# A change to a kernel

A Trainium2 kernel in raw Bass. Each change is traced through the code before it is run; then its result is given, and at the end why.

## The inputs

From the reference program:

~~~python
D_MODEL = 1024
BATCH = 1
SEQ = 256
DEPTH = 1
DEC_BATCH = 8
DEC_SEQ = 4
PAST_LEN = 2048
PAGE_SIZE = 128
POOL_WINDOWS = (2, 4, 8, 16)
POOL_GROUPS = len(POOL_WINDOWS)
POOL_GROUP_DIM = 128
POOL_DIM = POOL_GROUPS * POOL_GROUP_DIM
POOL_BUF = max(POOL_WINDOWS) - 1
N_HEADS = 8
HEAD_DK = 128
HEAD_DV = 128
QK_DIM = N_HEADS * HEAD_DK
V_DIM = N_HEADS * HEAD_DV
CONV_WIDTH = 4
CONV_DIM = 2 * QK_DIM + V_DIM
DELTA_CHUNK = 64
N_GROUPS = 4
EXPERTS_PER_GROUP = 8
N_EXPERTS = N_GROUPS * EXPERTS_PER_GROUP
TOP_K = 2
D_EXPERT = 256
IN_DIM = POOL_DIM + CONV_DIM + 2 * N_HEADS + V_DIM + 2 * D_MODEL
SPLITS = [int(s) for s in np.cumsum([POOL_DIM, CONV_DIM, N_HEADS, N_HEADS, V_DIM, D_MODEL])]
EPS = 1e-6
kernel_name = 'hybrid_pool_gdn_hmoe_step'
_drawn_inputs = setup_inputs
def setup_inputs(seed: int = 0) -> dict:
    key = jax.random.key(seed)
    ks = jax.random.split(key, 28)
    f32 = jnp.float32
    L = DEPTH
    def nrm(k, shape, scale):
        return jax.random.normal(k, shape, f32) * scale
    dt = jax.random.uniform(ks[11], (L, N_HEADS), f32, 0.001, 0.1)
    return {
        'x_prompt': nrm(ks[0], (BATCH, SEQ, D_MODEL), 1.0),
        'x_sample': nrm(ks[1], (DEC_BATCH, DEC_SEQ, D_MODEL), 1.0),
        'cache_pool': nrm(ks[2], (L, DEC_BATCH, POOL_BUF, POOL_DIM), 1.0),
        'cache_conv': nrm(ks[3], (L, DEC_BATCH, CONV_WIDTH - 1, CONV_DIM), 1.0),
        'state_delta': nrm(ks[4], (L, DEC_BATCH, N_HEADS, HEAD_DK, HEAD_DV), 0.3),
        'norm1_w': 1.0 + nrm(ks[5], (L, D_MODEL), 0.02),
        'w_in': nrm(ks[6], (L, D_MODEL, IN_DIM), D_MODEL ** -0.5),
        'w_pool': nrm(ks[7], (L, POOL_GROUPS, POOL_GROUP_DIM, POOL_GROUP_DIM), POOL_GROUP_DIM ** -0.5),
        'pool_scale': 1.0 + nrm(ks[8], (L, POOL_DIM), 0.1),
        'w_conv': nrm(ks[9], (L, CONV_WIDTH, CONV_DIM), CONV_WIDTH ** -0.5),
        'a_log': jnp.log(jax.random.uniform(ks[10], (L, N_HEADS), f32, 1.0, 16.0)),
        'dt_bias': jnp.log(jnp.expm1(dt)),
        'o_norm_w': 1.0 + nrm(ks[12], (L, HEAD_DV), 0.02),
        'w_branch_pool': nrm(ks[13], (L, POOL_DIM, D_MODEL), POOL_DIM ** -0.5),
        'w_branch_delta': nrm(ks[14], (L, V_DIM, D_MODEL), V_DIM ** -0.5),
        'w_out': nrm(ks[15], (L, D_MODEL, D_MODEL), D_MODEL ** -0.5),
        'norm2_w': 1.0 + nrm(ks[16], (L, D_MODEL), 0.02),
        'w_router_group': nrm(ks[17], (L, D_MODEL, N_GROUPS), D_MODEL ** -0.5),
        'b_router_group': nrm(ks[18], (L, N_GROUPS), 0.01),
        'w_router_expert': nrm(ks[19], (L, D_MODEL, N_GROUPS, EXPERTS_PER_GROUP), D_MODEL ** -0.5),
        'b_router_expert': nrm(ks[20], (L, N_GROUPS, EXPERTS_PER_GROUP), 0.01),
        'w_gate': nrm(ks[21], (L, N_EXPERTS, D_MODEL, D_EXPERT), D_MODEL ** -0.5),
        'w_up': nrm(ks[22], (L, N_EXPERTS, D_MODEL, D_EXPERT), D_MODEL ** -0.5),
        'w_down': nrm(ks[23], (L, N_EXPERTS, D_EXPERT, D_MODEL), D_EXPERT ** -0.5),
        'final_norm_w': 1.0 + nrm(ks[24], (D_MODEL,), 0.02),
    }
def setup_inputs(seed=0):
    import zlib
    import numpy as np
    out = dict(_drawn_inputs(seed))
    spreads = {}
    factors = {'b_router_expert': 5.374, 'final_norm_w': 2.856}
    for name, (base, spread) in spreads.items():
        noise = np.random.default_rng([zlib.crc32(name.encode()), seed]).standard_normal(out[name].shape)
        drawn = base * np.exp(spread * noise) if base else spread * noise
        out[name] = __import__('jax').numpy.asarray(drawn.astype(out[name].dtype))
    for name, factor in factors.items():
        out[name] = (out[name] * factor).astype(out[name].dtype)
    return out
~~~

## The kernel

This version passes the check below. Parts that the changes do not touch are left out, as marked.

~~~python
from contextlib import ExitStack
import concourse.bass as bass
from concourse import mybir
F32 = mybir.dt.float32
I32 = mybir.dt.int32
U32 = mybir.dt.uint32
ALU = mybir.AluOpType
ACT = mybir.ActivationFunctionType
AX = mybir.AxisListType
P = 128
D = 1024
KD = D // P
TP = 256
BD, TD = 8, 4
TS = BD * TD
T = TP + TS
TILES = [P, P, TS]
NT = len(TILES)
H = 8
DK = 128
NG = 4
PBUF = 15
CW = 4
NQKV = 3 * H
POOL_C, QKV_C = 0, NG * P
AB_C = QKV_C + NQKV * P
Z_C = AB_C + 2 * H
GATE_C = Z_C + H * P
NE, NGR, EPG = 32, 4, 8
FE = 256
QE = 4
CAP = P // QE
# ... lines 33 to 39 stand in the diff
EPS = 1e-6
SLOT = 8 * 256
RA = 6
PROJ = ([QKV_C + P * c for c in range(NQKV)] + [POOL_C + P * g for g in range(NG)]
        + [Z_C + P * h for h in range(H)] + [GATE_C + P * m for m in range(2 * KD)])
N_V, N_POOL, N_Z, N_GATE, N_PROJ = 2 * H, NQKV, NQKV + NG, NQKV + NG + H, len(PROJ)
IN_ITEMS = N_PROJ // 2
BP_ITEMS, BD_ITEMS, WO_ITEMS = 2, 4, 4
A_ITEMS = IN_ITEMS + BP_ITEMS + BD_ITEMS + WO_ITEMS
FAST = range(1, NQKV // 2)
SQUARES_AT = (2, 4, 7, 8)
HT, HK = T // 2, KD // 2
P1, P6, P5, P7, P2, P3, P4 = range(1, 8)
SUM2, SUM4, SUM7, SUM5, SUM6 = range(1, 6)
SLOT_OF = [i % 4 if i < NQKV // 2 else i % RA for i in range(A_ITEMS)]
def loads_in(s, upto=A_ITEMS):
    return sum(1 for i in range(upto) if SLOT_OF[i] == s)
def sums_slot(i):
    return 4 + i % 2
def reader_ahead(i, s):
    users = [j for j in range(i) if SLOT_OF[j] == s or (j in FAST and sums_slot(j) == s)]
    return max(users, default=None)
# ... lines 62 to 75 left out
TILE, HALF = 32, P // 2
# ... lines 77 to 98 left out
ORDER = (2, 0, 1)
LOGIT_BANK, RANK_BANK = {2: 6, 0: 7, 1: 6}, {2: 6, 0: 7, 1: 7}
PIECES = [(0, 0), (1, 0), (0, 1), (1, 1), (2, None)]
NY = len(PIECES)
LAST_PIECES = [(t, c) for half in range(2) for c in (2 * half, 2 * half + 1) for t in range(2)] + [(2, None)]
LAST_BACK = (0, 1, 4, 7)
PEEL = 2
FIRST_TURNS, TURN = 1 + NT + 2 * NT, 2 * NT + 1 + NT
def hybrid_step(nc, x_prompt, x_sample, cache_pool, cache_conv, state_delta, norm1_w, w_in, w_pool,
# ... lines 108 to 123 left out
    with ExitStack() as ctx:
# ... lines 125 to 129 left out
        arena = sb("arena", [P, ARENA])
# ... lines 131 to 140 left out
        X = low.take(2 * H * P)
# ... lines 142 to 150 left out
        St = X[:, 2 * 4 * P:2 * H * P].rearrange("p (h v) -> p h v", h=H)
# ... lines 152 to 169 left out
        at = T * 9 + 4 * 32
# ... lines 171 to 196 left out
        ident, ones, triU = [arena[:, kept_at + P * i:kept_at + P * i + P] for i in range(3)]
# ... lines 198 to 213 left out
        zb = X.rearrange("p (g r n) -> p g r n", g=SET, r=2)
# ... lines 215 to 219 left out
        Xc, Yt = by_tile(X[:, 0:2 * H * TILE], TILE), by_tile(X[:, 6 * H * TILE:8 * H * TILE], TILE)
        half = by_tile(X[:, 2 * H * TILE:6 * H * TILE], HALF)
# ... lines 222 to 225 left out
        sc = sb("sc", [P, 768])
        scat = [0]
        def scal(*dims):
            n = 1
            for d in dims:
                n *= d
            v = sc[:, scat[0]:scat[0] + n]
            scat[0] += n
            assert scat[0] <= 768
            if len(dims) == 2:
                v = v.rearrange("p (a b) -> p a b", a=dims[0])
            return v
        ss1, rs1 = scal(NT), scal(NT)
        ab = scal(NT, 2 * H)
        beta, g_ = scal(NT, H), scal(NT, H)
        t1, t2, t3, t4 = scal(NT, H), scal(NT, H), scal(NT, H), scal(NT, H)
        Gc, Gl = scal(NT, H), scal(NT, H)
        rqk = scal(NT, 2 * H)
        rq, rk = rqk[:, :, 0:H], rqk[:, :, H:2 * H]
        brk, nber, kds, eGl = scal(NT, H), scal(NT, H), scal(NT, H), scal(NT, H)
        nGc = scal(NT, H)
        eGd = scal(H, BD)
        NQ = 7
        qsrc, q4 = scal(NQ * H).rearrange("p (n h) -> p n h", n=NQ), scal(NQ * 2).rearrange("p (n j) -> p n j", n=NQ)
        Gc4, rk4, rq4, beta4, nber4, kds4, qs4 = [q4[:, i, :] for i in range(NQ)]
        oss, orr = scal(NT, H), scal(NT, H)
        gbd = scal(H, BD)
        sb_small = sb("sb_small", [P, 64])
        dtb, alog = sb_small[:, 8:8 + H], sb_small[:, 16:16 + H]
        bmask, invc = sb_small[:, 24:24 + BD], sb_small[:, 32:48]
        U4 = sb("U4", [TS, TS])
        B4 = sb("B4", [TS, TS])
        S4 = sb("S4", [TS, TS])
        qk_at = base_b + KD * T
        b = Cut(qk_at)
        x2 = b.take(2 * D).rearrange("p (n d) -> p n d", n=2)
        x2s = b.take(D // 4)
        slots.append(b.take(SLOT))
        n2_room = b.take(SLOT)
        n2b, n2bs = n2_room[:, 0:D], n2_room[:, D:D + D // 4]
        assert b.at <= qk_at + NQKV * T
        slots.extend(b.take(SLOT) for _ in range(3))
        G = b.take(NT * P).rearrange("p (n s) -> p n s", n=NT)
        back = b.take(T)
        assert b.at <= work0 and len(slots) == N_SLOTS
        x2p = b.take(2 * D).rearrange("p (n k q) -> p n k q", n=2, k=KD)
        x2d = b.take(D // 4).rearrange("p (k q) -> p k q", k=KD)
# ... lines 273 to 278 stand in the diff
        slots.append(b.take(SLOT))
        slots.append(n2_room)
        slots.append(arena[:, base_b:base_b + SLOT])
        slots.append(b.take(SLOT))
        assert b.at <= kept_at, (b.at, kept_at)
        sg = arena[:, base_b + SLOT:base_b + SLOT + FE]
        assert base_b + SLOT + FE <= qk_at
        act_ = h2T.rearrange("p k t -> p (k t)")[:, SLOT:SLOT + FE]
        fnb, fnbs = slots[SPARES[1]][:, 0:D], slots[SPARES[1]][:, D:D + D // 4]
        fn_row = slots[SPARES[2]][0:1, 0:D]
        wr_room = sb("wr", [P, KD * RW])
        wr = wr_room[:, :].rearrange("p (k n) -> p k n", k=KD)
        rb_ = sb("rb_", [P, RW])
        late_room = sb("late_room", [P, NT * 264 + 3 * P])
        r = late_room[:, 0:NT * 264].rearrange("p (t n) -> p t n", t=NT)
        mi = sb("mi", [P, NT, 16], U32)
        e0 = sb("e0", [P, NE])
        over = sb("over", [P, ROUNDS])
        more_i = sb("more_i", [P, 1], I32)
        strU, column_no, same_tok = [late_room[:, NT * 264 + P * i:NT * 264 + P * i + P] for i in range(3)]
        Gw = [late_room[:, P * i:P * i + P] for i in (4, 5)] + [wr_room[:, 0:P]]
        second = [wr_room[:, P:2 * P], strU, triU]
        dn_home = (late_room[:, 0:D // 2], sc[:, 256:256 + D // 2])
        def dn(at, n):
            half = at * 2 // D
            return dn_home[half][:, at - D // 2 * half:at - D // 2 * half + n]
        kept = sb("kept", [P, 3 * 2 * NT])
        w12, cf, cc = [kept[:, 2 * NT * i:2 * NT * i + 2 * NT].rearrange("p (t k) -> p t k", t=NT) for i in range(3)]
        place = sb("place", [P, 1])
        homes = [Sd[:, 0], Sd[:, 1], rows_d, rbd_room, late_room[:, 0:BD * P]] + [stage[:, BD * P * i:BD * P * i + BD * P] for i in range(3)]
        state = [v if i < 2 else (v.rearrange("p r h i -> p (r h i)") if i == 2 else v).rearrange("p (b v) -> p b v", b=BD)
                 for i, v in enumerate(homes)]
        rcat = [0]
        def rcut(*dims):
            n = 1
            for d in dims:
                n *= d
            v = r[:, :, rcat[0]:rcat[0] + n]
            rcat[0] += n
            assert rcat[0] <= r.shape[2]
            return v.rearrange("p t (a b) -> p t a b", a=dims[0]) if len(dims) == 2 else v
        lg, mxg, mxe, pen = rcut(RW), rcut(8), rcut(8), rcut(NGR)
# ... lines 321 to 327 stand in the diff
        tail_mid = sb_small[:, 5:7]
        def last_place(t, c):
            return x2s if t == 2 else x2[:, t, 256 * c:256 * c + 256]
        class Sems(dict):
            def __missing__(self, n):
                self[n] = sem(n)
                return self[n]
        S = Sems()
        ring_in = [sem(f"ring_in{i}") for i in range(N_SLOTS + 1)] + [S["x_in1"], S["x_in2"], sem("ring_in_base"), S["sd_out"]]
        def item_read(i):
            if i < IN_ITEMS:
                return S["proj"], product(i, P4) if i in FAST else chunk(2 * i + 1)
            i -= IN_ITEMS
            if i < BP_ITEMS:
                return S["bp_pe"], 4 * (i + 1)
            i -= BP_ITEMS
            if i < BD_ITEMS:
                return S["bd_pe"], delta_product(i, P4)
            return S["wo_pe"], len(WO_STEPS)
        free = [0] * N_PROJ
        for n in range(N_PROJ):
            free[n] = (free[n - 1] if n else 0) + (1 if n // 2 in FAST else 2 if n < N_POOL else 3 if n < N_Z else 1)
# ... lines 350 to 353 left out
        def added(i, k):
            return NT + len((SUM2, SUM4, SUM7, SUM5, SUM6)) * FAST.index(i) + k
        def weights_summed(i, k):
            return 1 + 4 * FAST.index(i) + k
# ... lines 358 to 387 left out
        def _(sp):
# ... lines 389 to 393 left out
            def diagonal_blocks():
# ... lines 395 to 407 left out
                sp.dma_start(X[:, 0:2 * H * TILE], x_image).then_inc(S["diag"], 16)
# ... lines 409 to 443 left out
            for i in range(A_ITEMS):
# ... lines 445 to 474 left out
                if i == RA + 15:
                    sp.wait_ge(S["memsets"], 1)
                    sp.dma_start(x_image, X[:, 0:2 * H * TILE]).then_inc(S["diag"], 16)
# ... lines 478 to 487 left out
                if i in STORE_AT:
                    store_states(STORE_AT.index(i))
# ... lines 490 to 521 left out
            part_load(1, w_up, QE + 1, SPARES[1])
            sp.wait_ge(S["bd_dve"], KD + 1)
            part_load(1, w_down, QE, EARLY_DOWN)
            for e, s in enumerate(ODD_GATES):
                sp.wait_ge(S["wo_pe"], WO_STEPS.index((1, WO_SLOTS.index(s))) + 1)
                part_load(1, w_gate, QE + e, s)
            part_load(1, w_up, QE + 3, SPARES[3])
            sp.wait_ge(S["xp_pool"], len(WO_STEPS))
            part_load(1, w_up, QE + 2, SPARES[2])
            sp.wait_ge(S["lgt"], NT)
            part_load(1, w_up, QE, SPARES[0])
            def pair_loads(i, ahead):
                first, then = (i % (QUADS // 2)) * (2 * QE), (ahead % (QUADS // 2)) * (2 * QE)
                gates(2 * i + 2, then, 0)
                if isinstance(i, int) and i == 0:
                    downs(1, first + QE)
                    ups(2, then)
                    gates(3, then + QE, 1)
                else:
                    ups(2 * i + 1, first + QE)
                    downs(2 * i + 1, first + QE)
                    gates(2 * i + 3, then + QE, 1)
# ... lines 544 to 550 left out
            last = ((end - 1) % (QUADS // 2)) * (2 * QE) + QE
# ... lines 552 to 567 left out
        def _(pool):
            chain = [0]
            def link(ins):
                chain[0] += 1
                ins.then_inc(S["pool_chain"], 1)
                pool.wait_ge(S["pool_chain"], chain[0])
            def fill(view, parts, pattern, base, mult, op, keep=1.0, other=0.0):
                link(nc.gpsimd.memset(view, keep))
                link(nc.gpsimd.affine_select(out=view, in_=view, compare_op=op, fill=other, base=base,
                                             pattern=pattern, channel_multiplier=mult))
            link(nc.gpsimd.memset(ident, 1.0))
            link(nc.gpsimd.memset(ones, 1.0))
            nc.gpsimd.affine_select(out=ident, in_=ident, compare_op=ALU.is_equal, fill=0.0, base=0,
                                    pattern=[[1, P]], channel_multiplier=-1).then_inc(S["masks"], 1)
            fill(triU, P, [[1, P]], 0, -1, ALU.is_ge)
            fill(above, P, [[1, P]], 0, -1, ALU.is_ge, 0.0, NEVER)
            for u in (U4, B4, S4):
                link(nc.gpsimd.memset(u[:, :], 1.0))
                v = u[:, :].rearrange("p (b t) -> p b t", t=TD)
                link(nc.gpsimd.affine_select(out=v, in_=v, compare_op=ALU.is_ge, fill=0.0, base=0,
                                             pattern=[[-TD, BD], [0, TD]], channel_multiplier=1))
                link(nc.gpsimd.affine_select(out=v, in_=v, compare_op=ALU.is_ge, fill=0.0, base=TD - 1,
                                             pattern=[[TD, BD], [0, TD]], channel_multiplier=-1))
            for u, b0 in ((U4, 0), (S4, -1)):
                link(nc.gpsimd.affine_select(out=u[:, :], in_=u[:, :], compare_op=ALU.is_ge, fill=0.0, base=b0,
                                             pattern=[[1, TS]], channel_multiplier=-1))
            link(nc.gpsimd.memset(lower, 1.0))
            link(nc.gpsimd.memset(lower[:, TILE // 2:TILE], 0.0))
            for q in range(7, 0, -1):
                v = lower[:, 0:TILE // 2]
                link(nc.gpsimd.affine_select(out=v, in_=v, compare_op=ALU.is_ge, fill=float(q % 2 == 0), base=-16 * q,
                                             pattern=[[0, TILE // 2]], channel_multiplier=1))
            link(nc.gpsimd.memset(bmask, 1.0))
            link(nc.gpsimd.affine_select(out=bmask, in_=bmask, compare_op=ALU.is_ge, fill=0.0, base=0,
                                         pattern=[[-TD, BD]], channel_multiplier=1))
            link(nc.gpsimd.affine_select(out=bmask, in_=bmask, compare_op=ALU.is_ge, fill=0.0, base=TD - 1,
                                         pattern=[[TD, BD]], channel_multiplier=-1))
            link(nc.gpsimd.memset(one_of_32, 0.0))
            link(nc.gpsimd.affine_select(out=one_of_32, in_=one_of_32, compare_op=ALU.not_equal, fill=1.0, base=0,
                                         pattern=[[1, 4], [-1, 32]], channel_multiplier=0))
            link(nc.gpsimd.memset(eye4, 0.0))
            for q in range(P // TS):
                link(nc.gpsimd.affine_select(out=eye4, in_=eye4, compare_op=ALU.not_equal, fill=1.0, base=-TS * q,
                                             pattern=[[-1, TS]], channel_multiplier=1))
            link(nc.gpsimd.iota(invc, pattern=[[1, 16]], base=1, channel_multiplier=0,
                                allow_small_or_imprecise_dtypes=True))
            link(nc.gpsimd.iota(e0[:, :], pattern=[[1, NE]], base=0, channel_multiplier=0,
                                allow_small_or_imprecise_dtypes=True))
            link(nc.gpsimd.iota(over[:, :], pattern=[[CAP, ROUNDS]], base=0, channel_multiplier=0,
                                allow_small_or_imprecise_dtypes=True))
            nc.gpsimd.iota(place[:, :], pattern=[[1, 1]], base=0, channel_multiplier=1,
                           allow_small_or_imprecise_dtypes=True).then_inc(S["masks"], 1)
# ... lines 620 to 676 left out
            nc.gpsimd.memset(X, 0.0).then_inc(S["memsets"], 1)
# ... lines 678 to 681 left out
            nc.gpsimd.affine_select(out=xd, in_=xd, compare_op=ALU.not_equal, fill=1.0, base=0,
                                    pattern=[[1, 16], [-1, 16]], channel_multiplier=0).then_inc(S["memsets"], 1)
# ... lines 684 to 709 left out
            nc.gpsimd.memset(X[:, 2 * H * TILE:6 * H * TILE], 0.0).then_inc(S["memsets"], 1)
            pool.wait_ge(S["sub_done"], 1)
            for h in range(H):
                nc.gpsimd.tensor_tensor(state[h], state[h], eGd[:, h, :].unsqueeze(2).to_broadcast([P, BD, P]),
                                        ALU.mult).then_inc(S["sd_mul"], 1)
            def sum_delta_weights(j):
                item = IN_ITEMS + BP_ITEMS + j
                w = slots[SLOT_OF[item]].rearrange("p (k n) -> p k n", k=KD)
                a11, a12, a21, a22 = w[:, 0:HK, 0:P], w[:, HK:KD, 0:P], w[:, 0:HK, P:2 * P], w[:, HK:KD, P:2 * P]
                s1, s2, s3, s4 = [delta_sums(j)[:, i] for i in range(4)]
                pool.wait_ge(ring_in[SLOT_OF[item]], 16 * loads_in(SLOT_OF[item], item + 1))
                if j >= 2:
                    pool.wait_ge(S["bd_pe"], delta_product(j - 2, P4))
                nc.gpsimd.tensor_tensor(s1, a21, a22, ALU.add).then_inc(S["cols"], 1)
                pool.wait_ge(S["cols"], delta_summed(j, 1))
                nc.gpsimd.tensor_tensor(s2, s1, a11, ALU.subtract).then_inc(S["cols"], 1)
                nc.gpsimd.tensor_tensor(s3, a11, a21, ALU.subtract).then_inc(S["cols"], 1)
                pool.wait_ge(S["cols"], delta_summed(j, 2))
                nc.gpsimd.tensor_tensor(s4, a12, s2, ALU.subtract).then_inc(S["cols"], 1)
            pool.wait_ge(S["y_pe"], 3)
            pool.wait_ge(S["merge"], N_MERGE)
            sum_delta_weights(0)
# ... lines 732 to 737 stand in the diff
                link(nc.gpsimd.affine_select(out=same_tok[:, :], in_=same_tok[:, :], compare_op=ALU.not_equal, fill=1.0,
                                             base=shift, pattern=[[-1, P]], channel_multiplier=1))
            pool.wait_ge(S["misc_in"], 16 * 5)
            link(nc.gpsimd.memset(wr[:, :, NGR:8], 0.0))
            nc.gpsimd.memset(rb_[:, NGR:8], LOW).then_inc(S["cols"], 1)
            for j in range(1, BD_ITEMS):
                sum_delta_weights(j)
            pool.wait_ge(S["y_done"], N_Y)
            pool.wait_ge(S["nb_in"], 16 * 5)
            for n, (t, j) in enumerate(WO_STEPS):
                pool.wait_ge(S["wo_dve"], n + 1)
                if t == 2:
                    nc.gpsimd.tensor_tensor(x2d, x2s.rearrange("p (q k) -> p k q", k=KD), n2bs.rearrange("p (q k) -> p k q", k=KD),
                                            ALU.mult).then_inc(S["xp_pool"], 1)
                else:
                    cols = slice(256 * j, 256 * j + 256)
                    nc.gpsimd.tensor_tensor(x2p[:, t, :, TS * j:TS * j + TS], x2[:, t, cols].rearrange("p (q k) -> p k q", k=KD),
                                            n2b[:, cols].rearrange("p (q k) -> p k q", k=KD), ALU.mult).then_inc(S["xp_pool"], 1)
            pool.wait_ge(S["xp"], NT + 3)
            for t in range(2):
                pool.wait_ge(S["wo_sq"], len(WO_STEPS) + t + 1)
# ... lines 759 to 761 left out
        def _(act):
            chain = [0]
            def link(ins):
                chain[0] += 1
                ins.then_inc(S["act_chain"], 1)
                act.wait_ge(S["act_chain"], chain[0])
# ... lines 768 to 777 left out
            def x_root(t):
                act.wait_ge(S["sums"], ORDER.index(t) + 1)
# ... lines 780 to 992 left out
            def step_square(n):
# ... lines 994 to 996 left out
                nc.scalar.activation(xgT_room[:, 256 * (n % 4):256 * (n % 4) + 256], src, ACT.Square,
# ... lines 998 to 1007 left out
            def root(t):
                act.wait_ge(S["z_dve"], 2 * ORDER.index(t) + 1)
                nc.scalar.activation(rs1[:, t:t + 1], rs1[:, t:t + 1], ACT.Sqrt).then_inc(S["z_root"], 1)
            def scale_rows(t):
                act.wait_ge(S["z_dve"], 2 * ORDER.index(t) + 2)
# ... lines 1013 to 1108 left out
            before = end * (2 * NY) - NY
            def square(to, src, room, added):
                act.wait_ge(S["m_yadd"], before + added)
# ... lines 1112 to 1119 left out
            for t in range(2):
                square(lead[:, t:t + 1], x2[:, t, 0:512], xgT_room[:, 512 * t:512 * t + 512], 3 + t)
            act.wait_ge(S["m_dn1"], end * 2 + 1)
            nc.scalar.activation(dn(768, 256), ps[3][:, 0:256], ACT.Copy).then_inc(S["m_dnA"], 1)
            for j in range(4, 8):
                t, c = LAST_PIECES[j]
                act.wait_ge(S["wo_sq"], len(WO_STEPS) + 2)
                square((tail_mid if c == 2 else tail_sq)[:, t:t + 1], last_place(t, c),
                       xgT_room[:, 256 * (j - 4):256 * (j - 4) + 256], j + 1)
# ... lines 1129 to 1140 left out
        def _(pe):
# ... lines 1142 to 1145 left out
            def warm(n):
                for _ in range(n):
                    last = mm(ps[5][:, T:T + P], ones, ident, start=True, stop=True)
# ... lines 1149 to 1154 left out
            def scale_rows_out(t):
                m = TILES[t]
                pe.wait_ge(S["xn"], ORDER.index(t) + 2)
                mm(ps[t][:, T:T + m], ones[0:m, :], rs_diag[0:m, t, 0:m], start=True, stop=True).then_inc(S["x_t"], 1)
# ... lines 1159 to 1183 left out
            def block_product(to, left, right, first=True):
                for k in range(HK):
                    last = mm(to[:, 0:HT], left[:, k, :], right[:, k, :], start=(first and k == 0), stop=(k == HK - 1),
                              skip_group_check=True)
# ... lines 1188 to 1259 left out
            def decay_sums():
                bank = ps[7][:, T:T + 192]
                pe.wait_ge(S["g_done"], 1)
                for t in range(2):
                    mm(bank[:, 64 + 8 * t:72 + 8 * t], triU, g_[:, t], start=False, stop=True, skip_group_check=True)
                    mm(bank[:, 96 + 8 * t:104 + 8 * t], ones, g_[:, t], start=False, stop=True, skip_group_check=True)
                mm(bank[0:TS, 80:88], U4[:, :], g_[0:TS, 2], start=False, stop=True, skip_group_check=True)
                mm(bank[0:TS, 112:120], B4[:, :], g_[0:TS, 2], start=False, stop=True, skip_group_check=True)
                mm(bank[:, 128:192], ones[0:TS, :], gbd[0:TS].rearrange("p h b -> p (h b)"),
                   start=False, stop=True, skip_group_check=True).then_inc(S["pe_G"], 1)
            def nothing():
                pass
            for i in FAST:
# ... lines 1273 to 1280 left out
                if i in SQUARES_AT:
                    squares(SQUARES_AT.index(i))
# ... lines 1283 to 1326 left out
            def sample_rows():
                pe.wait_ge(S["decrb"], 3)
                pe.wait_ge(S["wp_ev"], NG)
                for g, own in enumerate(QUAD):
                    mm(ps[7][own, 0:6 * TS], ones[0:TS, 0:TS], rbd[:, g].rearrange("p r j i -> p (r j i)"), start=True, stop=True)
# ... lines 1332 to 1543 left out
            early, late = range(NG // 2), range(NG // 2, NG)
# ... lines 1545 to 1549 left out
            branch_pool(0, late)
# ... lines 1551 to 1555 left out
            branch_pool(1, late)
# ... lines 1557 to 1571 left out
            branch_pool(4, late)
# ... lines 1573 to 1578 left out
            def delta_block(bank, left, right, first=True):
                for k in range(HK):
                    last = mm(bank[:, 0:HT], left[:, k, :], right[:, k, :], start=(first and k == 0), stop=(k == HK - 1),
                              skip_group_check=True)
# ... lines 1583 to 1613 left out
            def wo_half(n, ks):
                t, j = WO_STEPS[n]
                bank = ps[4 + n % 2]
                for k in ks:
                    if n == 0:
                        pe.wait_ge(S["bd_dve"], k + 1)
                    if t == 2:
                        for q in range(WO_ITEMS):
                            w = slots[SLOT_OF[A_ITEMS - WO_ITEMS + q]].rearrange("p (k n) -> p k n", k=KD)
                            last = mm(bank[TS * q:TS * q + TS, 0:256], merged[:, k, TP:T], w[:, k, :],
                                      start=(k == 0), stop=(k == KD - 1))
                    else:
                        w = slots[SLOT_OF[A_ITEMS - WO_ITEMS + j]].rearrange("p (k n) -> p k n", k=KD)
                        last = mm(bank[:, 0:256], merged[:, k, P * t:P * t + P], w[:, k, :],
# ... lines 1628 to 1635 left out
                    src = x2s[:, P * c:P * c + P] if t == 2 else x2[:, t, 256 * j + P * c:256 * j + P * c + P]
                    last = flip(ps[2 + n % 2][:, P * c:P * c + P], src, P)
                last.then_inc(S["h2_t"], 1)
            def step_logits(n):
                t, j = WO_STEPS[n]
                if n <= LAST_STEP - 1:
                    pe.wait_ge(S["h2_ev"], n + 1)
                else:
                    pe.wait_ge(S["h2_last"], 1)
                if n == 0:
                    pe.wait_ge(S["bd_dve"], KD + 1)
                chunks = range(KD) if t == 2 else (2 * j, 2 * j + 1)
                for k in chunks:
                    for own in ([slice(TS * g, TS * g + TS) for g in range(4)] if t == 2 else [slice(0, P)]):
                        last = mm(ps[LOGIT_BANK[t]][own, 0:RW], h2T[:, k, P * t:P * t + TILES[t]], wr[:, k, :],
                                  start=(k == 0), stop=(k == KD - 1))
                if chunks[-1] == KD - 1:
                    last.then_inc(S["lgt"], 1)
            def step_rank(t, earlier, own):
                bank = ps[RANK_BANK[t]]
                before = ORDER[:ORDER.index(t)]
# ... lines 1657 to 1669 stand in the diff
                    to = ps[k // 4][:, P * (k % 4):P * (k % 4) + P]
                    if t == 2:
                        for g in range(4):
                            own = slice(TS * g, TS * g + TS)
                            ins = mm(to[own, :], x2d[own, k, :], G[own, 2, :],
                                     start=(first and k % 4 == 0), stop=(last_tile and k % 4 == 3), skip_group_check=True)
                    else:
                        ins = mm(to, x2p[:, t, k, :], G[:, t, :],
                                 start=(first and k % 4 == 0), stop=(last_tile and k % 4 == 3), skip_group_check=True)
                    if last_tile and k % 4 == 3:
                        ins.then_inc(S[f"m_g{k // 4}"], 1)
            def sample_squares(n):
                if n == 1:
                    pe.wait_ge(S["wo_sq"], 1)
                else:
                    pe.wait_ge(S["wo_sq"], len(WO_STEPS) + len(LAST_PIECES) - 2)
                mm(ps[7][:, 0:1], same_tok[:, :], oss[:, 2, 0:1] if n == 1 else tail_sq[:, 2:3],
                   start=True, stop=True).then_inc(S["ssq_pe"], 1)
            for n in range(len(WO_STEPS)):
                if n == 0:
                    for j in range(WO_ITEMS):
# ... lines 1691 to 1702 left out
                if n == 6:
                    pe.wait_ge(S["seating"], 2)
# ... lines 1705 to 1711 left out
            pe.wait_ge(S["seating"], 4)
# ... lines 1713 to 1724 left out
            def rank_totals():
                for s in ORDER:
                    m = TILES[s]
                    last = mm(ps[6][:, 0:NE], ones[0:m, :], picks[0:m, s, :], start=(s == ORDER[0]), stop=(s == ORDER[-1]))
# ... lines 1729 to 1732 left out
            def loaded(table, i, u):
                n = i + 1 if table in (EVEN_GATES, ODD_GATES) else 2 * i + u + 1
                for s in table:
                    base = loads_in(s) if s < RA else 0
# ... lines 1737 to 1742 left out
                    if (s in UPS or s == DOWNS[0]) and not (isinstance(n, int) and n == 1):
                        base -= 1
                    pe.wait_ge(ring_in[s], (n + base) * 16)
            def products(i, u, table, to):
                w = [slots[s].rearrange("p (k n) -> p k n", k=KD) for s in table]
                for k in range(KD):
                    if table in (EVEN_GATES, ODD_GATES) and k == 4:
                        pe.wait_ge(S["m_xg1"], 2 * i + u + 1)
                    for e in range(QE):
                        last = mm(to[CAP * e:CAP * e + CAP, 0:FE], xgT[:, k, CAP * e:CAP * e + CAP], w[e][:, k, :],
# ... lines 1753 to 1776 left out
            def final_weights():
                pe.wait_ge(S["nb_in"], 16 * 6)
                pe.wait_ge(S["m_sg"], 2 * PEEL)
                for c in range(2):
                    for at in (0, 256):
                        last = mm(ps[c][:, at:at + 256], ones[0:1, :], fn_row[:, 512 * c + at:512 * c + at + 256],
                                  start=True, stop=True)
                    last.then_inc(S["lgt"], 1)
                for g in range(4):
                    last = mm(ps[2][TS * g:TS * g + TS, FE:2 * FE], ones[0:1, 0:TS], fn_row[:, 256 * g:256 * g + 256],
# ... lines 1787 to 1794 left out
            def down_half(u, table, half):
                for c in range(2):
                    for e in range(QE):
                        w = slots[table[e]].rearrange("p (c n) -> p c n", c=2)
                        last = mm(ps[5 + half][CAP * e:CAP * e + CAP, :], actT[:, c, CAP * e:CAP * e + CAP],
                                  w[:, c, 512 * half:512 * half + 512], start=(c == 0), stop=(c == 1))
                last.then_inc(S[f"m_dn{half}"], 1)
            def way_back(q, u, pieces):
                for j in pieces:
                    t, half = PIECES[j]
                    bank = ps[4 if (NY * u + j) % 2 else 7]
# ... lines 1806 to 1811 left out
                    if t == 2:
                        for g in range(4):
                            last = mm(bank[TS * g:TS * g + TS, 0:256], back[:, TP:T], dn(256 * g, 256),
                                      start=True, stop=True)
                    else:
                        last = mm(bank[:, :], back[:, P * t:P * t + P], dn(512 * half, 512),
                                  start=True, stop=True)
                    last.then_inc(S["m_y"], 1)
            def last_down(half, part, c):
                bank = ps[((5, 2), (6, 3))[half][part]]
                at = 512 * half + 256 * part
                for e in range(QE):
                    w = slots[LAST_DOWNS[e]].rearrange("p (c n) -> p c n", c=2)
                    last = mm(bank[CAP * e:CAP * e + CAP, 0:256], actT[:, c, CAP * e:CAP * e + CAP],
                              w[:, c, at:at + 256], start=(c == 0), stop=(c == 1))
                return last
            def last_back(q, pieces):
                for j in pieces:
                    t, c = LAST_PIECES[j]
                    bank = ps[LAST_BACK[j % 4]]
                    if j >= 4:
                        pe.wait_ge(S["m_yadd"], (q + 1) * NY + (j - 3))
                    if t == 2:
                        for g in range(4):
                            last = mm(bank[TS * g:TS * g + TS, 0:256], back[:, TP:T], dn(256 * g, 256),
                                      start=True, stop=True)
                    else:
                        last = mm(bank[:, 0:256], back[:, P * t:P * t + P], dn(256 * c, 256),
# ... lines 1840 to 1870 left out
            def last_pair(i):
# ... lines 1872 to 1891 left out
                pe.wait_ge(S["last_in0"], 16 * QE)
# ... lines 1893 to 1897 left out
                pe.wait_ge(S["last_in1"], 16 * QE)
# ... lines 1899 to 1905 left out
                pe.wait_ge(S["ab_in"], 16 * (3 + QE))
# ... lines 1907 to 1924 left out
        def _(dve):
            V = nc.vector
            chain = [0]
            def link(ins):
                chain[0] += 1
                ins.then_inc(S["dve_chain"], 1)
                dve.wait_ge(S["dve_chain"], chain[0])
            def last_as(ins, s, v):
                ins.then_inc(S[s], 1)
                dve.wait_ge(S[s], v)
            def spread(v, m, n):
                return v.unsqueeze(2).to_broadcast([m, v.shape[1], n])
            last_as(V.memset(sc[:, :], 1.0), "xn", 1)
            def x_mean(t):
                m = TILES[t]
                dve.wait_ge(S["sq_sum"], ORDER.index(t) + 1)
                V.tensor_scalar(rs1[0:m, t:t + 1], ss1[0:m, t:t + 1], 1.0 / D, EPS, ALU.mult, ALU.add).then_inc(S["sums"], 1)
            def x_scale(t):
                m = TILES[t]
                dve.wait_ge(S["root_tap"], ORDER.index(t) + 1)
                link(V.reciprocal(rs1[0:m, t:t + 1], rs1[0:m, t:t + 1]))
                V.tensor_scalar(rs_diag[0:m, t, 0:m], ident[0:m, 0:m], rs1[0:m, t:t + 1], None, ALU.mult).then_inc(S["xn"], 1)
            def x_scale_rows(t):
                dve.wait_ge(S["x_t"], ORDER.index(t) + 1)
# ... lines 1949 to 1959 left out
            last_as(V.tensor_copy(smallT[:, 0:117], ps[7][:, T:T + 117]), "small_ev", 1)
# ... lines 1961 to 1980 left out
            def conv(n, first, last=CW - 1):
# ... lines 1982 to 1984 left out
                for j in range(first, last + 1):
                    ins = V.scalar_tensor_tensor(c, e[:, j:j + NACC], smallT[:, NQKV * j + n:NQKV * j + n + 1], c,
# ... lines 1987 to 1991 left out
            def later_tokens(n, src, bank):
                e = E[n % 3]
                dve.wait_ge(S["raw_cp"], n - 2)
                V.tensor_tensor(e[:, CW - 1 + HT:CE], src[:, 0:TP - HT], bank[:, 0:TP - HT], ALU.add)
                return V.tensor_tensor(e[:, CE:EW].rearrange("p (b r) -> p b r", b=BD)[:, :, CW - 1:],
                                       src[:, TP - HT:HT].rearrange("p (b t) -> p b t", b=BD),
                                       bank[:, TP - HT:HT].rearrange("p (b t) -> p b t", b=BD), ALU.add)
# ... lines 1999 to 2056 left out
            def decays_in():
                bank = ps[7][:, T:T + 192]
                dve.wait_ge(S["pe_G"], 1)
                dve.wait_ge(S["g_done"], 1)
                for t, m in enumerate(TILES):
                    link(V.tensor_copy(Gc[0:m, t, :], bank[0:m, 64 + 8 * t:72 + 8 * t]))
                    link(V.tensor_copy(Gl[0:m, t, :], bank[0:m, 96 + 8 * t:104 + 8 * t]))
            def decays_end():
                bank = ps[7][:, T:T + 192]
                link(V.tensor_copy(eGd, bank[:, 128:192].rearrange("p (h b) -> p h b", h=H)))
# ... lines 2067 to 2070 left out
            def squares_by_token():
                dve.wait_ge(S["ssd"], 5)
                for t, m in enumerate(TILES):
# ... lines 2074 to 2076 left out
                    link(V.tensor_scalar(q, by_head[:, 0:2, :], float(DK), EPS * DK, ALU.mult, ALU.add))
# ... lines 2078 to 2136 left out
            def window(g):
# ... lines 2138 to 2152 left out
                last_as(V.scalar_tensor_tensor(pooled[:, g, TP:T].rearrange("p (b t) -> p b t", b=BD), new(src), 1.0 / w,
# ... lines 2154 to 2163 left out
            def prep(h):
# ... lines 2165 to 2173 left out
                for c in range(2):
                    for j, (to, by) in enumerate(((aqT, Dt[:, P * c:P * c + P]), (AT, AT[:, 2 * h + c, :]))):
                        ins = V.scalar_tensor_tensor(to[:, 2 * h + c, :], products[:, TP * c + P * j:TP * c + P * j + P],
# ... lines 2177 to 2211 left out
            def sample_values():
# ... lines 2213 to 2217 left out
                last_as(V.tensor_copy(vnq, quads(ps[7][:, 0:2 * P])), "decdve", 8)
# ... lines 2219 to 2253 left out
            for i in range(1, 16):
# ... lines 2255 to 2257 left out
                ins = V.tensor_reduce(xd[:, i, 0:i], pr, AX.X, ALU.add)
# ... lines 2259 to 2262 left out
            def tiles_flipped():
                dve.wait_ge(S["diag"], 16 * 19)
                V.transpose(XTc.rearrange("p g c -> p (g c)"), X[:, 0:2 * H * TILE]).then_inc(S["xt_ev"], 1)
# ... lines 2266 to 2300 left out
            def scan_r(n):
# ... lines 2302 to 2305 left out
                ins = V.tensor_tensor(by_head(R4), by_head(ps[2][:, :]), spread(beta[:, c, own], P, P), ALU.mult)
                if c == 1:
                    link(ins)
                    dve.wait_ge(S["ks_pe"], hg + 1)
                    for i in range(SET):
                        at = slice(P * i, P * i + P)
                        ins = V.scalar_tensor_tensor(R4[:, at], ps[0][:, at], nber[:, c, SET * hg + i:SET * hg + i + 1], R4[:, at],
# ... lines 2313 to 2320 left out
            def scan_s(n):
# ... lines 2322 to 2325 left out
                else:
                    for i in range(SET):
                        h = SET * hg + i
                        ins = V.scalar_tensor_tensor(St[:, h, :], St[:, h, :], eGl[:, 1, h:h + 1], ps[6][:, P * i:P * i + P],
# ... lines 2330 to 2445 left out
                V.scalar_tensor_tensor(v, ps[4 + n % 2][:, 0:256], 0.5, v, ALU.mult, ALU.add).then_inc(S["wo_dve"], 1)
            def row_scale(t):
# ... lines 2448 to 2454 left out
                dve.wait_ge(S["z_root"], ORDER.index(t) + 1)
                V.reciprocal(rs1[:, t:t + 1], rs1[:, t:t + 1]).then_inc(S["z_dve"], 1)
                dve.wait_ge(S["z_dve"], 2 * ORDER.index(t) + 2)
            def lead_sum(t):
                dve.wait_ge(S["wo_sq"], 4 * t + 4)
                link(V.tensor_reduce(lead[:, t:t + 1], oss[:, t, 0:WO_ITEMS - 1], AX.X, ALU.add))
                link(V.tensor_scalar(lead[:, t:t + 1], lead[:, t:t + 1], D * EPS, None, ALU.add))
            def pick(t):
                dve.wait_ge(S["lgt"], ORDER.index(t) + 1)
                link(V.scalar_tensor_tensor(lg[:, t, :], ps[LOGIT_BANK[t]][:, 0:RW], rs1[:, t:t + 1], rb_[:, :],
                                            ALU.mult, ALU.add))
                link(V.max(mxg[:, t, :], lg[:, t, 0:8]))
                link(V.max_index(mi[:, t, 0:8], mxg[:, t, :], lg[:, t, 0:8]))
                link(V.tensor_scalar(pen[:, t, :], e0[:, 0:NGR], mi[:, t, 0:1], LOW, ALU.not_equal, ALU.mult))
                le = lg[:, t, 8:RW].rearrange("p (g e) -> p g e", g=NGR)
                link(V.tensor_tensor(le, le, spread(pen[:, t, :], P, EPG), ALU.add))
                link(V.max(mxe[:, t, :], lg[:, t, 8:RW]))
                link(V.max_index(mi[:, t, 8:16], mxe[:, t, :], lg[:, t, 8:RW]))
                link(V.tensor_tensor(oh[:, t], e0[:, :].unsqueeze(1).to_broadcast([P, 2, NE]), spread(mi[:, t, 8:10], P, NE),
                                     ALU.is_equal))
                V.tensor_tensor(picks[:, t, :], oh[:, t, 0, :], oh[:, t, 1, :], ALU.add).then_inc(S["seating"], 1)
            def seat(t):
# ... lines 2477 to 2490 stand in the diff
                    row_scale(2)
                if n == 2:
                    pick(2)
                if n == 4:
                    seat(2).then_inc(S["m_G"], 1)
                    lead_sum(0)
                if n == 5:
                    row_scale(0)
                    pick(0)
                if n == 6:
                    seat(0).then_inc(S["m_G"], 1)
                if n == 7:
                    lead_sum(1)
            dve.wait_ge(S["h2_t"], len(WO_STEPS))
            V.tensor_copy(h2T[:, KD - 2:KD, P:2 * P], ps[2 + LAST_STEP % 2][:, 0:256].rearrange("p (c t) -> p c t", c=2)).then_inc(S["h2_last"], 1)
            row_scale(1)
            pick(1)
            seat(1).then_inc(S["m_G"], 1)
            V.tensor_tensor(eg4, lg[:, :, 0:NGR], mxg[:, :, 0:1].to_broadcast([P, NT, NGR]), ALU.subtract).then_inc(S["rt_d"], 1)
            V.tensor_tensor(ed, mxe[:, :, 1:2], mxe[:, :, 0:1], ALU.subtract).then_inc(S["rt_d"], 1)
            def wait_from(s, v):
                if not isinstance(v, int) or v >= 1:
                    dve.wait_ge(s, v)
            def rows_in(q):
                dve.wait_ge(S["m_g0"], q + 1)
# ... lines 2516 to 2521 stand in the diff
            link(V.scalar_tensor_tensor(cf, rnd, float(NE * CAP - CAP), spot, ALU.mult, ALU.add))
            dve.wait_ge(S["rt_e"], 2)
            link(V.tensor_reduce(pg, eg4, AX.X, ALU.add))
            link(V.tensor_scalar(w12[:, :, 1:2], ed, 1.0, None, ALU.add))
            link(V.tensor_tensor(w12[:, :, 0:1], w12[:, :, 1:2], pg, ALU.mult))
            link(V.reciprocal(w12[:, :, 0:1], w12[:, :, 0:1]))
            V.tensor_tensor(w12[:, :, 1:2], w12[:, :, 0:1], ed, ALU.mult).then_inc(S["rt_d"], 1)
            dve.wait_ge(S["ranked"], NT + 1)
            link(V.tensor_reduce(cnt, ps[6][:, 0:NE], AX.X, ALU.max))
            link(V.tensor_tensor(itc, cnt.to_broadcast([P, ROUNDS]), over[:, :], ALU.is_gt))
            link(V.tensor_reduce(itf, itc, AX.X, ALU.add))
            V.tensor_scalar(more_i[:, :], itf, float(QUADS // 2), -float(QUADS // 2), ALU.mult, ALU.add).then_inc(S["route"], 1)
            def seats_of_next(src, turns):
                V.tensor_scalar(cc, src, float(P), None, ALU.subtract).then_inc(S["turns"], 1)
                dve.wait_ge(S["turns"], turns + 1)
                for t in ORDER:
                    V.tensor_scalar(G[:, t, :], column_no[:, :], cc[:, t, 0:1], None, ALU.is_equal).then_inc(S["turns"], 1)
                dve.wait_ge(S["turns"], turns + (1 + NT))
                for t in ORDER:
                    ins = V.scalar_tensor_tensor(G[:, t, :], column_no[:, :], cc[:, t, 1:2], G[:, t, :], ALU.is_equal, ALU.add)
                ins.then_inc(S["m_G"], 1)
            def seat_weights(src, turns):
                for t in ORDER:
                    m = TILES[t]
                    for k, to in ((0, Gw[t][0:m, :]), (1, second[t][0:m, :])):
                        V.tensor_scalar(to, column_no[0:m, :], src[0:m, t, k:k + 1], w12[0:m, t, k:k + 1], ALU.is_equal,
                                        ALU.mult).then_inc(S["turns"], 1)
                dve.wait_ge(S["turns"], turns + 2 * NT)
                for t in ORDER:
                    m = TILES[t]
                    ins = V.tensor_tensor(Gw[t][0:m, :], Gw[t][0:m, :], second[t][0:m, :], ALU.add)
# ... lines 2553 to 2563 left out
            def add_pieces(q, u, pieces):
                for j in pieces:
                    t, half = PIECES[j]
                    bank = ps[4 if (NY * u + j) % 2 else 7]
                    dve.wait_ge(S["m_y"], q * NY + (j + 1))
                    v = x2s if t == 2 else x2[:, t, 512 * half:512 * half + 512]
                    V.tensor_tensor(v, v, bank[:, 0:v.shape[1]], ALU.add).then_inc(S["m_yadd"], 1)
# ... lines 2571 to 2664 left out
~~~

## The check

Each version is built for the chip and then run in the instruction-level simulator with its race detector on. The run must end, and the outputs must be finite and agree with the reference within bounds. A version can fail by a data race, a semaphore race, a deadlock, NaN or inf, wrong values, a read of memory that it has not written, or a refusal by the build. The simulator fills memory that was never written with NaN and refuses most reads of bytes that still belong to an earlier tile. The race detector takes semaphore waits and drains, with what follows from them, as order. Queue order serves between TensorE's matmuls and transposes, except in the row-tile case below; on another engine it does not order a compute instruction's write after an earlier compute instruction's read, whatever the distance. It also counts as data races, when nothing orders them, two engines on one PSUM bank and 32-partition quadrant, reads included; two matmuls from different row tiles of one tiling mode into one bank and quadrant; and two Pool instructions in which different Q7 cores both read or both write the same 16 partitions, the cores being counted from each operand's start partition. A wait on an engine's compute instruction covers its earlier compute instructions. Most reads of SBUF or PSUM bytes last written under another tensor's name are refused, padding included.

## Change 1, to the kernel above

~~~diff
--- before.py
+++ after.py
@@ -33,7 +33,7 @@
 ROUNDS = -(-T // CAP)
 QUADS = NE // QE
 MORE_MAX = (ROUNDS - 1) * QUADS // 2
-FAR = 1.0e6
+STEP = 1024
 NEVER = -1.0e30
 LOW = -3.0e38
 RW = 8 + NE
@@ -273,6 +273,7 @@
         h2T = b.take(KD * T).rearrange("p (k t) -> p k t", k=KD)
         xgT_room = b.take(KD * P)
         xgT = xgT_room.rearrange("p (k t) -> p k t", k=KD)
+        seat_code, expert_code = xgT_room[:, 5 * P:6 * P], xgT_room[:, 5 * P - NE:5 * P]
         actT = b.take(FE).rearrange("p (c t) -> p c t", c=2)
         assert b.at <= b_end, (b.at, b_end)
         slots.append(h2T.rearrange("p k t -> p (k t)")[:, 0:SLOT])
@@ -321,7 +322,7 @@
         oh, prode = rcut(2, NE), rcut(2, NE)
         picks = rcut(NE)
         eg4, ed, pg = rcut(NGR), rcut(1), rcut(1)
-        rank, spot, late, near, rnd = rcut(2), rcut(2), rcut(2), rcut(2), rcut(2)
+        code, rank, spot, rnd = rcut(2), rcut(2), rcut(2), rcut(2)
         full = rcut(2, ROUNDS - 1)
         cnt, itf, itc = sb_small[:, 1:2], sb_small[:, 2:3], sb_small[:, 48:48 + ROUNDS]
         lead, tail_sq = sb_small[:, 3:5], sb_small[:, 57:61]
@@ -732,6 +733,10 @@
             pool.wait_ge(S["sd_out"], 16 * H)
             fill(strU[:, :], P, [[1, P]], -1, -1, ALU.is_ge)
             link(nc.gpsimd.iota(column_no[:, :], pattern=[[1, P]], base=0, channel_multiplier=0,
+                                allow_small_or_imprecise_dtypes=True))
+            link(nc.gpsimd.iota(seat_code.rearrange("p (e c) -> p e c", e=QE), pattern=[[STEP, QE], [1, CAP]], base=0,
+                                channel_multiplier=0, allow_small_or_imprecise_dtypes=True))
+            link(nc.gpsimd.iota(expert_code, pattern=[[STEP // P, NE]], base=0, channel_multiplier=0,
                                 allow_small_or_imprecise_dtypes=True))
             link(nc.gpsimd.memset(same_tok[:, :], 0.0))
             for shift in range(-P + TS, P, TS):
@@ -1657,13 +1662,15 @@
                 if own:
                     pe.wait_ge(S["seating"], 2 * ORDER.index(t) + 1)
                 if earlier:
+                    mm(bank[:, 0:NE], ones, expert_code, start=True, stop=False, skip_group_check=True)
                     for s in before:
                         m = TILES[s]
-                        mm(bank[:, 0:NE], ones[0:m, :], picks[0:m, s, :], start=(s == before[0]), stop=False)
+                        mm(bank[:, 0:NE], ones[0:m, :], picks[0:m, s, :], start=False, stop=False, skip_group_check=True)
                 if own:
                     m = TILES[t]
                     for at in range(0, P, m):
-                        last = mm(bank[at:at + m, 0:NE], strU[0:m, 0:m], picks[0:m, t, :], start=(not before), stop=True)
+                        last = mm(bank[at:at + m, 0:NE], strU[0:m, 0:m], picks[0:m, t, :], start=False, stop=True,
+                                  skip_group_check=True)
                     last.then_inc(S["ranked"], 1)
             def gathers(t, first=False, last_tile=False):
                 for k in range(KD):
@@ -2477,14 +2484,9 @@
                 dve.wait_ge(S["ranked"], ORDER.index(t) + 1)
                 link(V.tensor_tensor(prode[:, t], oh[:, t], ps[RANK_BANK[t]][:, 0:NE].unsqueeze(1).to_broadcast([P, 2, NE]),
                                      ALU.mult))
-                last_as(V.tensor_reduce(rank[:, t, :], prode[:, t], AX.X, ALU.add), "seating", 2 * ORDER.index(t) + 2)
-                link(V.scalar_tensor_tensor(spot[:, t, :], mi[:, t, 8:10], float(CAP), rank[:, t, :], ALU.mult, ALU.add))
-                link(V.tensor_scalar(late[:, t, :], rank[:, t, :], float(CAP), FAR, ALU.is_ge, ALU.mult))
-                link(V.tensor_tensor(near[:, t, :], spot[:, t, :], late[:, t, :], ALU.add))
-                return seat_rows(t, near)
-            def seat_rows(t, seats):
-                link(V.tensor_scalar(G[:, t, :], column_no[:, :], seats[:, t, 0:1], None, ALU.is_equal))
-                return V.scalar_tensor_tensor(G[:, t, :], column_no[:, :], seats[:, t, 1:2], G[:, t, :], ALU.is_equal, ALU.add)
+                last_as(V.tensor_reduce(code[:, t, :], prode[:, t], AX.X, ALU.add), "seating", 2 * ORDER.index(t) + 2)
+                link(V.tensor_scalar(G[:, t, :], seat_code, code[:, t, 0:1], None, ALU.is_equal))
+                return V.scalar_tensor_tensor(G[:, t, :], seat_code, code[:, t, 1:2], G[:, t, :], ALU.is_equal, ALU.add)
             for n in range(len(WO_STEPS)):
                 step_evac(n)
                 if n == 1:
@@ -2516,6 +2518,8 @@
                 wait_from(S["m_up"], q)
                 V.tensor_copy(xgT[:, 0:4, :].rearrange("p k t -> p (k t)"), ps[0][:, :]).then_inc(S["m_xg0"], 1)
             rows_in(0)
+            link(V.scalar_tensor_tensor(rank, mi[:, :, 8:10], -float(STEP), code, ALU.mult, ALU.add))
+            link(V.scalar_tensor_tensor(spot, mi[:, :, 8:10], float(CAP), rank, ALU.mult, ALU.add))
             link(V.tensor_tensor(full, rank.unsqueeze(3).to_broadcast([P, NT, 2, ROUNDS - 1]),
                                  over[:, 1:].unsqueeze(1).unsqueeze(1).to_broadcast([P, NT, 2, ROUNDS - 1]), ALU.is_ge))
             link(V.tensor_reduce(rnd, full, AX.X, ALU.add))
~~~

### Trace

1. The diff, in order.
   - `FAR` is replaced by `STEP = 1024`.
   - `seat_code` and `expert_code` become views of `xgT_room`: columns 640:768 and 608:640.
   - `rcut` drops `late` and `near` and adds `code`, so four two-wide cuts remain in place of five.
   - Pool gains two chained iotas after `column_no`.
   - `step_rank` gains `mm(bank[:, 0:NE], ones, expert_code, start=True...)`. The other rank matmuls turn to `start=False`.
   - `seat` reduces into `code` and compares it with `seat_code` on DVE. It no longer computes `spot`, `late` and `near`, and `seat_rows` goes.
   - After `rows_in(0)`, DVE rebuilds `rank` and `spot` for all tiles.

2. Arithmetic. `expert_code` holds 8e in every partition, since `STEP // P` is 8. `ones` summed over 128 partitions gives 1024e. The strict upper matmul and the earlier tiles add the rank. There are 288 tokens, each with two different experts, so a rank is at most 287, below 1024. The largest code is 31*1024+287 = 32031, exact in fp32. `oh` selects one expert per pick, so `code` = 1024e + rank.

3. Seats. `seat_code` column 32e+c is 1024e+c for e = 0..3 and c = 0..31. Column 0 is 0, column 37 is 1029 and column 127 is 3103. A pick of expert 1 with rank 5 has code 1029, hence column 37. A rank of 32 gives 1056, which matches no column, and expert 4 gives at least 4096, also no match. The old `FAR` test is therefore replaced soundly.

4. The delayed part. `rank = -1024*e + code` reads `mi[:, :, 8:10]` and `code`. `spot = 32*e + rank` follows it. Both go through `link`, and they precede `full` and `cf`, which read them. The u32 input `mi` was already an input of the same instruction kind, with fp32 output. All these operands are in SBUF.

5. Operand shapes. The `seat_code` view splits 128 columns as (4, 32), matching `pattern=[[STEP, QE], [1, CAP]]`. `expert_code` has 32 columns for a pattern of 32. Both are SBUF, legal for Pool. The views are disjoint: 608:640 and 640:768. They lie inside the 1024 columns of `xgT_room`, so no new space is taken.

6. PSUM start. When `step_rank` runs with `earlier`, the new matmul covers all 128 partitions and columns 0:32 with `start=True`, and later ones accumulate. For t=2, the own matmuls at 0, 32, 64 and 96 write inside that range. For a call on t=2 with `earlier` false there would be no start in the group, so bank 6 could keep the logits of t=2. The calls are among the lines left out, so this stays open and carries no weight.

7. Bank reuse. Own and earlier in one call wait on `seating` before the new matmul. For t=2 that wait is 1, which `pick(2)` raises after reading logits in bank 6. For t=0 it is 3, after `pick(0)` has read bank 7. For t=1 the target is bank 7, and the printed `pe.wait_ge(S["seating"], 4)` covers the reduction of tile 0. That reduction follows the read of bank 7 through `link`. Where the calls are as these waits suggest, the bank is clear.

8. Who else owns `xgT_room` between the iotas and the last seat? The iotas are issued after the `sd_out` wait and before `for j in range(1, BD_ITEMS): sum_delta_weights(j)`, well before the output steps. During those steps ACT runs `step_square(n)`, printed as
   `nc.scalar.activation(xgT_room[:, 256 * (n % 4):256 * (n % 4) + 256], src, ACT.Square`.
   That elementwise result is throwaway scratch, but it really is written.

9. Ranges by hand. n=0 gives 0:256, n=1 gives 256:512, n=2 gives 512:768 and n=3 gives 768:1024. n=4 gives 0:256 again, n=6 gives 512:768 and n=8 gives 0:256. Thus n=2 and n=6 cover 608:768 completely, which is both new constants. Could those steps be absent? `lead_sum(0)` waits for `wo_sq` 4 and adds `oss[:, 0, 0:3]`. `lead_sum(1)` waits for 8 and adds the same three of tile 1. Pool later waits for `len(WO_STEPS) + t + 1`. The squares of steps 1..3 and 5..7 are therefore issued, and 2 and 6 are among them.

10. Readers. `seat(2)` runs on DVE at n=4, `seat(0)` at n=6 and `seat(1)` after the loop. All three read 640:768. PE reads 608:640 in the new matmul. The constants are written once and never refilled, so `seat(1)` would compare with squares of activations. Wrong seats would follow even if all accesses were ordered.

11. Is the order complete? Take step 6. Its product is added into `x2` with `.then_inc(S["wo_dve"], 1)`, and the square of that piece can only follow that addition. At n=6 DVE issues `seat(0)` after `step_evac(6)`. Between them it waits only for `ranked` 2 and its own sums and chain. `ranked` 2 comes from PE, which waited for `seating` 3, raised by `pick(0)` at n=5, before the step 6 addition. None of these printed waits names `wo_sq` 7. The earlier `lead_sum(0)` wait is `wo_sq` 4, which cannot cover square 6. In the other direction, square 6 has no printed wait for `m_G` 2 or `seating` 4.

12. So ACT's write of 512:768 and DVE's read of 640:768 in `seat(0)` have no printed order either way. The same pair exists between ACT and PE's read of `expert_code` for tile 0. For square 2 against `seat(2)`, an h2 evacuation on ACT may give an order through PE, but the deciding lines are left out. Queue order is no help, as the accesses are on different engines, and the Trainium skill's big-picture page says engines meet only through semaphores.

13. Correction to step 5: the views are in bounds and disjoint from each other, but not free for their lifetime. The final `square` calls also write `xgT_room`, after seating, and add nothing.

14. Weighing. The overwrite of both constants is certain, and wrong values would follow from it in every order. The unordered overlap of square 6 with the reads for tile 0 is met earlier, by the race detector, before outputs are compared. Left-out waits could order all of it, leaving wrong values as second choice. The forecast is a data race on `xgT_room`.

Verdict before the run: it fails with a data race (chance of passing: 4 in 100).

### Result

The version failed with a data race.

~~~text
RaceCondition: Single-core race (core 0)
WRITE(arena) without proper synchronization with prior op READ(arena) which is PE instruction #1544, but this WRITE is only synchronized with PE instructions through #1541.
Prior Instruction I-3815 :  PE Matmult wait:S[seating]>=3 out=[dt.float32@ps7_set:[[512, 128], [1, 32]]] in=[dt.float32@arena_set+45312:[[50560, 128], [1, 32]], dt.float32@arena_set+50304:[[50560, 128], [1, 128]]] start_tensor_calc=True stop_tensor_calc=False tile_size=(128, 128) tile_position=(0, 0) 
Current Instruction I-1639 : ACT Activation wait:S[wo_dve]>=7 out=[dt.float32@arena_set+45216:[[50560, 128], [1, 256]], dt.float32@sc_set+557:[[768, 128], [1, 1]]] in=[dt.float32@arena_set+28160:[[50560, 128], [1, 256]], 0, 1, 0] func=ActivationFunctionType.Square  update:S[wo_sq]++1
~~~

## Trying a fix

Steps 9 to 12 found it. I-1639 is square 6 (`wo_dve` 7), writing 256 columns from 45216; I-3815 reads `expert_code` at 45312, tile 0. Both constants need room unwritten until `seat(1)`: `sc[:, 608:768]`, holding only spent `gbd` and uncut columns.

~~~diff
--- before.py
+++ after.py
@@ -274,5 +274,5 @@
         xgT_room = b.take(KD * P)
         xgT = xgT_room.rearrange("p (k t) -> p k t", k=KD)
-        seat_code, expert_code = xgT_room[:, 5 * P:6 * P], xgT_room[:, 5 * P - NE:5 * P]
+        seat_code, expert_code = sc[:, 5 * P:6 * P], sc[:, 5 * P - NE:5 * P]
         actT = b.take(FE).rearrange("p (c t) -> p c t", c=2)
         assert b.at <= b_end, (b.at, b_end)
~~~

The printed cuts of `sc` end at 660, with `gbd` at 596:660. PE reads `gbd` in `decay_sums`, before the products behind Pool's `y_pe` wait. `dn_home` covers the columns again only after the gathers wait for the seats. Squares keep `xgT_room` to themselves. Remaining risks are a left-out late use of `gbd` and the open call of `step_rank` for tile 2 from step 6; both look unlikely. Chance of passing: 86 in 100.

The patched version passed the check.

The run confirms that the square no longer meets these reads, and the check reported no second fault; the patched version was not run on a chip. The squares have `xgT_room` to themselves only during the output steps: `rows_in` later fills `xgT` there. The patch cures the fault, adds no wait and gives up no part of the change. That `gbd` is spent, and that `decay_sums` lies behind Pool's `y_pe` wait, lean partly on left-out lines; the run reported nothing against either.

## Why change 1 failed

The check's rule decides the case: ACT's write needs semaphore order after PE's earlier read, and queue order does not cross engines. Before the change no seat constant lived in `xgT_room`: seats came from `column_no` in `late_room`, which the squares do not write.

A chip would be harmed: the n = 2 square overwrites both constants before `seat(1)` in any order, so wrong seats would follow (not run).

The trace in hindsight. The forecast was right. Step 9 decided it: n = 2 and n = 6 cover 512:768. The reported write's second output, `sc_set+557`, is `oss[:, 1, 1]` (548 + 8 + 1), which confirms tile and step. Step 12 named the reported pair; the DVE pair of step 11 is not named by the message. Step 5 stopped at bounds, and step 13 corrected it for lifetime. Steps 6, 7 and 12 leaned on left-out calls or waits. The result settles step 12 for PE's read: no unseen wait orders the write after it. The wrong values of step 10 were not run on their own. The patched version passes with the calls as they stand, so the doubt of step 6 did not turn into a fault.

To carry over. When a change parks constants in a shared scratch buffer, list every later writer of that buffer, working out rotating slices such as `256 * (n % 4)` by hand. A writer whose slice meets the constants before their last read destroys them, ordered or not; one that comes after that read, where a compute instruction makes it, needs an order by a semaphore or a drain.
